# A change to a kernel

A Trainium2 kernel in Tile. Each change is traced through the code before it is run; then its result is given, and at the end why.

## The inputs

From the reference program:

~~~python
D_MODEL = 1024
BATCH = 1
SEQ = 256
DEPTH = 2
D_MIX = D_MODEL
D_FF = 2816
NORM_EPS = 1e-6
CONV_W = 4
A_WIDTH = 384
A_HEADS = 6
A_HEAD_DIM = A_WIDTH // A_HEADS
LRU_C = 8.0
B_WIDTH = 384
B_HEADS = 6
B_HEAD_DIM = B_WIDTH // B_HEADS
B_GROUPS = 2
B_STATE = 128
B_CHUNK = 128
B_CONV_DIM = B_WIDTH + 2 * B_GROUPS * B_STATE
B_IN = B_WIDTH + B_CONV_DIM + B_HEADS
C_WIDTH = 256
C_GROUPS = 4
C_GROUP_DIM = C_WIDTH // C_GROUPS
C_CHUNK = 128
IN_COLS = 2 * A_WIDTH + B_IN + 2 * C_WIDTH
DEPTH_2 = 1
SSM_WIDTH = D_MODEL // 2
SSM_GROUP = 16
SSM_GROUPS = SSM_WIDTH // SSM_GROUP
SSM_STATE = 64
DT_MIN = 1e-3
DT_MAX = 1e-1
CONV_CH = D_MODEL // 2
CONV_K = 3
HEAD_DIM = 64
N_HEADS = (D_MODEL // 2) // HEAD_DIM
N_KV_HEADS = 2
GQA = N_HEADS // N_KV_HEADS
ATTN_WIDTH = N_HEADS * HEAD_DIM
KV_WIDTH = N_KV_HEADS * HEAD_DIM
CMP_BLOCK = 32
SEL_BLOCK = 64
N_SELECT = 16
WINDOW = 512
CMP_HIDDEN = 256
Q_CHUNK = 64
FORCE_SCORE = 1e4
NSA_BRANCHES = 3
MIX_BRANCHES = 3
RMS_EPS = 1e-6
def setup_inputs(seed=0):
    out = dict(first_inputs(seed))
    for name, value in second_inputs(seed + 1).items():
        if name != "x":
            out[name + "_2"] = value
    return out
def setup_inputs(seed=0):
    import zlib
    import numpy as np
    out = dict(_drawn_inputs(seed))
    spreads = {}
    factors = {'lru_b_r': 26.412,
     'lru_b_i': 8.0,
     'sgu_ln_g': 3.511,
     'sgu_ln_b': 8.0,
     'mix_norm_g_2': 5.507,
     'ssm_lam_re_2': 200.0,
     'q_norm_g_2': 64.0,
     'k_norm_g_2': 64.0,
     'cmp_pe_2': 49.232,
     'ffn_norm_g_2': 45.578,
     'ssm_lam_im_2': 64.0,
     'ssm_b_re_2': 64.0,
     'ssm_b_im_2': 64.0,
     'ssm_c_re_2': 64.0,
     'ssm_c_im_2': 64.0,
     'ssm_d_2': 4.507,
     'ssm_log_dt_2': 64.0,
     'ssm_w_glu_2': 3.823,
     'cmp_w1_2': 4.454,
     'cmp_w2_2': 4.01}
    for name, (base, spread) in spreads.items():
        noise = np.random.default_rng([zlib.crc32(name.encode()), seed]).standard_normal(out[name].shape)
        drawn = base * np.exp(spread * noise) if base else spread * noise
        out[name] = jnp.asarray(drawn.astype(out[name].dtype))
    for name, factor in factors.items():
        out[name] = (out[name] * factor).astype(out[name].dtype)
    return out
~~~

## The kernel

This version passes the check below. Parts that the changes do not touch are left out, as marked.

~~~python
import numpy as np
from contextlib import ExitStack
import concourse.bacc as bacc
import concourse.bass as bass
import concourse.tile as tile
from concourse import mybir as _mybir
from concourse.bass_utils import run_bass_kernel_spmd
F32 = _mybir.dt.float32
F32R = _mybir.dt.float32r
BF16 = _mybir.dt.bfloat16
I32 = _mybir.dt.int32
AF = _mybir.ActivationFunctionType
# ... lines 13 to 15 left out
S = 256
# ... lines 17 to 24 left out
class Feeder:
# ... lines 26 to 29 left out
        self.raw, self.hl = {}, {}
# ... lines 31 to 42 left out
        t = self.pool.tile([128, 2048], F32, tag="raw", bufs=self.RAW, name="raw")
# ... lines 44 to 46 left out
        self.raw[self.loaded] = v
        self.loaded += 1
    def _split(self, low=True):
        nc = self.nc
        i, (a0, a1, c0, c1) = self.units[self.split]
        raw = self.raw[i][:, a0:a1, c0:c1]
# ... lines 53 to 59 left out
        self.owed.append((l, raw, h, i, end))
# ... lines 61 to 64 left out
        for l, raw, h, i, end in self.owed:
# ... lines 66 to 91 left out
def chunk(w, k0, nk, *ranges, ua=None, uc=None):
    parts, at = [], 0
    for c0, n in ranges:
        parts.append((at, cols(w, k0, nk, c0, n)))
# ... lines 96 to 99 left out
def ffn_specs(w_gu, w_down, cuts=(4, 4)):
    out = [chunk(w_gu, sum(cuts[:i]), n, (0, 256), (FF, 256), ua=2) for i, n in enumerate(cuts)]
    for j in range(256, FF, 256):
        out.append(chunk(w_gu, 0, KT, (j, 256), uc=128))
        out.append(chunk(w_gu, 0, KT, (FF + j, 256), uc=128))
    for half in range(2):
        for k in range(0, FT, 4):
            out.append(chunk(w_down, k, min(4, FT - k), (half * 512, 512), ua=2))
    return out
class Net:
# ... lines 110 to 112 left out
        self.wp = ctx.enter_context(tc.tile_pool(name="weights", bufs=1))
        self.act = ctx.enter_context(tc.tile_pool(name="act", bufs=1))
        self.tiny = ctx.enter_context(tc.tile_pool(name="tiny", bufs=2))
        self.ps = ctx.enter_context(tc.tile_pool(name="ps", bufs=1, space=bass.MemoryType.PSUM))
    def mm(self, name="mm"):
        return self.ps.tile([128, 512], F32, tag="mm", bufs=4, name=name)
    def tr(self, name="tr"):
        return self.ps.tile([128, 512], F32, tag="tr", bufs=3, name=name)
    def mm3(self, ps, a, b, start, stop):
        mm = self.nc.tensor.matmul
        mm(ps, a[0], b[0], start=start, stop=False)
        mm(ps, a[0], b[1], start=False, stop=False)
        mm(ps, a[1], b[0], start=False, stop=stop)
    def fm(self, ps, x, w=None, c0=0):
# ... lines 127 to 131 left out
    def fm_sum(self, out):
        nc = self.nc
        wh, wl = self.feed.get()
        nk = wh.shape[1]
        p = self.mm()
        for k in range(nk):
            if k == 0:
                nc.tensor.matmul(p, wh[:, k, :], self.xx[:, k, :], start=True, stop=False)
            nc.tensor.matmul(p[:, :S], wl[:, k, :], self.xh[:, k, :], start=False, stop=False)
            if k:
                nc.tensor.matmul(p, wh[:, k, :], self.xx[:, k, :], start=False, stop=k == nk - 1)
        nc.scalar.activation(out, p[:, S:], AF.Copy)
        nc.vector.tensor_tensor(out, p[:, :S], out, op=OP.add)
# ... lines 145 to 156 left out
    def tm(self, ps, x, nk, last=0, between=None, steps=()):
# ... lines 158 to 192 left out
        def T(k):
            k = "rs_%s%s" % (k, shape[1:])
            return self.tiny.tile(shape, F32, tag=k, name=k)
# ... lines 196 to 219 left out
        raw = self.act.tile([16, 128], F32, name="g1raw")
# ... lines 221 to 231 left out
        ps = self.tr()
# ... lines 233 to 237 left out
    def col_params(self, name, rows, head=None):
        nc = self.nc
        raw = self.act.tile([128, D], F32, tag="junk", bufs=1, name="prow")[:, :128]
        nc.vector.memset(raw, 0.0)
        at, where = 0, {}
# ... lines 243 to 252 left out
        yield
        ps = self.tr()
# ... lines 255 to 257 left out
        yield t, where
    def turn(self, t):
        self.turned = []
        for k0 in (0, 4):
# ... lines 262 to 265 left out
            self.turned.append(ps)
# ... lines 267 to 270 left out
        at = [(self.turned[k // 4][:, k % 4 * 128:k % 4 * 128 + 128], k) for k in ks]
# ... lines 272 to 276 left out
    def enter(self, next_g):
        nc, feed = self.nc, self.feed
        x = (self.xh, self.xl)
        ps = [self.mm() for _ in range(2)]
# ... lines 281 to 285 left out
        if self.first:
# ... lines 287 to 293 left out
            for i in range(4):
                if i:
                    us.append(feed.take(1)[0])
# ... lines 297 to 332 left out
        ps = self.tr()
# ... lines 334 to 337 left out
    def times_r(self, out, ps, n=2):
        self.nc.vector.tensor_tensor(out.rearrange("p (a t) -> p a t", a=n), ps.rearrange("p (a t) -> p a t", a=n),
                                     self.rb[:, None, :].to_broadcast([128, n, S]), op=OP.mult)
# ... lines 341 to 395 left out
        ps = [self.mm() for _ in range(2)]
# ... lines 397 to 402 left out
        ps = [self.mm() for _ in range(2)]
# ... lines 404 to 407 left out
        ps = [[self.mm() for _ in range(2)] for _ in range(2)]
# ... lines 409 to 442 left out
    def ffn(self, next_g, post, scale, during=None):
        nc, tc = self.nc, self.tc
        with tc.tile_pool(name="hid", bufs=1) as hp:
# ... lines 446 to 449 left out
            def T(name):
                return hp.tile([128, 512], F32, tag=name, bufs=2, name=name)
# ... lines 452 to 459 left out
            for j in range(2, FT, 2):
                sg, hf = T("sg"), T("hf")
                for p in (sg, hf):
                    for o in range(2):
                        self.fm_sum(p[:, o * S:(o + 1) * S])
# ... lines 465 to 468 left out
                    if p is (hf if j == 2 else sg):
                        self.times_r(sg, sg)
# ... lines 471 to 484 left out
    def s5_params(self, p, pool, dram):
# ... lines 486 to 507 left out
        def T(shape, name, bufs=1):
            return sp_.tile(shape, F32, tag=name, bufs=bufs, name=name)
        raw = [T([128, 16, 16], "braw%d" % e) for e in range(2)]
# ... lines 511 to 522 left out
        for _ in range(4):
            yield
        cols_, at = next(gen)
# ... lines 526 to 531 left out
        yield
        V.tensor_tensor(mag, lre, dt, op=OP.mult)
        self.exp(mag, mag)
        yield
# ... lines 536 to 550 left out
        yield
# ... lines 552 to 564 left out
        yield
# ... lines 566 to 583 left out
        yield
# ... lines 585 to 592 left out
        for i in range(3):
            kl.append(power(kl[-1], "k"))
            lam.append(power(lam[-1], "l"))
# ... lines 596 to 606 left out
        yield
        db = [dram.tile([128, 4, 2, 4, 128], F32, name=k) for k in ("dram_b", "dram_c")]
        db.append(dram.tile([128, 4, 4, 128], F32, name="dram_d"))
# ... lines 610 to 623 left out
        for q in range(5):
            if q < 4:
                times(V, ts[2], ts[3], bw[q % 2], raw, kl[q], False)
            if not q:
                yield
            else:
# ... lines 630 to 655 left out
                if q < 4:
                    yield
            if q < 4:
                times(G, ts[0], ts[1], cw[1 + q % 2], cc, lam[q], True)
                G.dma_start(db[1][:, q].rearrange("p e J n -> p (e J n)"), flat(cw[1 + q % 2]))
                yield
# ... lines 662 to 674 left out
    def s5(self, p, uT, sp):
# ... lines 676 to 682 left out
        yield
        def t4(name, bufs=1):
# ... lines 685 to 703 left out
            t1, t2, t3, t4_ = t4("t1"), t4("t2"), t4("t3"), t4("t4")
            G.tensor_tensor(t3, bi, c, op=OP.mult)
            G.tensor_tensor(t4_, br, s, op=OP.mult)
            V.tensor_tensor(t1, br, c, op=OP.mult)
            V.tensor_tensor(t2, bi, s, op=OP.mult)
            V.tensor_tensor(t1, t1, t2, op=OP.add)
            V.tensor_tensor(t3, t3, t4_, op=OP.subtract)
            for g in (t1, t3):
                for jj in range(4):
                    m = p["m4"][:, 4 * J + jj:4 * J + jj + 1].to_broadcast([128, 64])
                    V.tensor_tensor_scan(g[:, jj, :], m, g[:, jj, :], 0.0, op0=OP.mult, op1=OP.add)
            gr, gi = t1, t3
            hr, hi, t5, t6 = t4("hr", 2), t4("hi", 2), t4("t2"), t4("t4")
            G.tensor_tensor(hi, gr, s, op=OP.mult)
            G.tensor_tensor(t6, gi, c, op=OP.mult)
            V.tensor_tensor(hr, gr, c, op=OP.mult)
            V.tensor_tensor(t5, gi, s, op=OP.mult)
            V.tensor_tensor(hr, hr, t5, op=OP.subtract)
            V.tensor_tensor(hi, hi, t6, op=OP.add)
            return hr, hi
        def outputs(J, h):
            ps = self.tr()
            for lag in range(4):
                PE.matmul(ps[:, lag * 64:256], dT[:, lag, J, :], uT[:, J, 0:4 - lag, :].rearrange("p i k -> p (i k)"),
                          start=lag == 0, stop=False)
            for i in range(4):
                for jj in range(4):
                    sl = slice(32 * jj, 32 * jj + 32)
                    for e in range(2):
                        PE.matmul(ps[sl, i * 64 + 1:i * 64 + 64], cT[:, i, e, J, sl], h[e][:, jj, :63],
                                  start=False, stop=i == 3 and e == 1, tile_position=(0, 32 * jj))
            A.activation(uT[:, J].rearrange("p i k -> p (i k)"), ps[:, :S], AF.Copy)
        um = [masked(0)]
        yield
        h = {}
        for J in range(6):
            if J > 1:
                outputs(J - 2, h.pop(J - 2))
            if J < 4:
                h[J] = states(J)
            yield
    def heads(self, p, d, pool):
        nc = self.nc
        V, A, PE = nc.vector, nc.scalar, nc.tensor
        def T(shape, name, bufs=1):
            return pool.tile(shape, F32, tag=name, bufs=bufs, name=name)
        kz = [[q[:, 512:].rearrange("p (h t) -> p h t", h=2) for q in d["qq"]],
              [T([128, 2, S], "kT%d" % i) for i in range(2)]]
        for k in kz:
            for half in range(2):
                nc.gpsimd.memset(k[half], 0.0)
        ss = T([128, 2, 12], "ss")
        def squares(key, at):
            junk = self.act.tile([128, D], F32, tag="junk", bufs=1, name="junk")
            for t in range(2):
                n = d[key][t].shape[-1]
                sq = junk[:, t * 512:t * 512 + n]
                A.activation(sq, d[key][t], AF.Square)
                V.tensor_reduce(ss[:, t, at:at + n // 64], sq.rearrange("p (h d) -> p h d", d=64), axis=AX.X, op=OP.add)
        squares("q", 0)
        yield
        squares("ks", 8)
        squares("kw", 10)
        d["g"] = g = T([128, 2, 24], "g")
        for t in range(2):
            A.activation(g[:, t, :], d["gates"][t], AF.Tanh, scale=0.5)
        r, _ = self.rsqrt(ss, 1.0 / 64)
        V.tensor_scalar(g, g, 0.5, 0.5, op0=OP.mult, op1=OP.add)
        gq = T([128, 1], "gq")
        V.tensor_scalar(gq, p["q_norm"][:, 0:1], 0.125, None, op0=OP.mult)
        for t in range(2):
            q3 = d["q"][t].rearrange("p (h d) -> p h d", d=64)
            V.tensor_tensor(q3, q3, r[:, t, 0:8, None].to_broadcast([128, 8, 64]), op=OP.mult)
        kn = {}
        for i, kk in enumerate(("ks", "kw")):
            for t in range(2):
                kn[i, t] = T([128, 2, 2, 64], "kn", 2)
                k3 = d[kk][t].rearrange("p (h d) -> p h d", d=64)
                for dup in range(2):
                    V.tensor_tensor(kn[i, t][:, :, dup, :], k3,
# ... lines 784 to 789 stand in the diff
                    ps = self.tr()
                    for j in range(4):
                        PE.transpose(ps[:, j * 128:(j + 1) * 128], d["q"][t][:, j * 128:(j + 1) * 128], self.ident)
                    A.activation(qT[:, :, t * 128:(t + 1) * 128], ps.rearrange("p (j t) -> p j t", j=4), AF.Copy,
                                 scale=gq)
            ps = self.tr()
            for t in range(2):
                for h in range(2):
                    c = h * 256 + t * 128
                    PE.transpose(ps[:, c:c + 128], kn[i, t][:, h].rearrange("p a d -> p (a d)"), self.ident)
            for half in range(2):
                sl = slice(half * 64, half * 64 + 64)
                A.activation(kz[i][half][sl].rearrange("p h t -> p (h t)"), ps[sl], AF.Copy,
                             scale=p["k_norm"][sl, i + 1:i + 2])
            d["kT", i] = kz[i]
        yield
    def compressed(self, p, d, T, tr32):
        nc = self.nc
        V, G, A, PE = nc.vector, nc.gpsimd, nc.scalar, nc.tensor
        w2 = T([128, 2, 2, 64], "w2")
        G.dma_start(w2, self.io["cmp_w2_2"][0].rearrange("w (m p) d -> p w m d", p=128))
        R = []
        for i in range(2):
            ps = self.tr()
            PE.matmul(ps[:, :S], self.swap, d["kv"][i], start=True, stop=True)
            rf = self.act.tile([128, D], F32, tag="junk", bufs=1, name="rf")
            rf = rf[:, :256].rearrange("p (i h c) -> p i h c", i=16, h=2)
            pe = p["pe"][:, 16 * i:16 * i + 16, None]
            for h in range(2):
                for par in range(2):
                    sl = slice(par * 64, par * 64 + 64)
                    src = d["kv"][i] if h == par else ps[:, :S]
                    V.tensor_tensor(rf[sl, :, h, :],
                                    src[sl].rearrange("p (c i b) -> p b i c", c=8, b=2)[:, par],
                                    pe[sl].to_broadcast([64, 16, 8]), op=OP.add)
            r = tr32([128, 16, 32], "r%d" % i)
            self.split(r[:, :, 0:16], r[:, :, 16:32], rf.rearrange("p i h c -> p i (h c)"))
            R.append(r)
        yield
        hid = T([128, 2, 2, 16], "hid")
        sums = []
        def hidden(i):
            ps = self.tr()
            for m in range(2):
                PE.matmul(ps[:, m * 16:(m + 1) * 16], sums[i][0:32, m * 128:(m + 1) * 128], self.both,
                          start=True, stop=True)
            V.tensor_copy(hid[:, i].rearrange("p m c -> p (m c)"), ps[:, :32])
        for i in range(2):
            for part in range(2):
                ps = self.tr()
                for k in range(8 * part, 8 * part + 8):
                    if k % 4 == 0:
                        w = self.feed.get()
                    for a in range(2):
# ... lines 844 to 856 stand in the diff
        V.tensor_tensor(h2, hc, hc, op=OP.mult)
        V.tensor_scalar(h2, h2, 0.044715, 1.0, op0=OP.mult, op1=OP.add)
        V.tensor_tensor(h2, h2, hc, op=OP.mult)
        A.activation(h2, h2, AF.Tanh, scale=float(np.sqrt(2.0 / np.pi)))
        V.scalar_tensor_tensor(h2, h2, 1.0, hc, op0=OP.add, op1=OP.mult)
        V.tensor_scalar(hc, h2, 0.5, None, op0=OP.mult)
        yield
        ps = self.tr()
        for i in range(2):
            for m in range(2):
                PE.matmul(ps[0:16, i * 64:(i + 1) * 64], hid[:, i, m, :], w2[:, i, m, :],
                          start=m == 0, stop=m == 1)
        kv = T([16, 2, 64], "ckv")
        V.tensor_copy(kv.rearrange("p a d -> p (a d)"), ps[0:16, :128])
        sk = T([16, 1], "sk")
        junk = self.act.tile([128, D], F32, tag="junk", bufs=1, name="junk")
        A.activation(junk[0:16, 0:64], kv[:, 0, :], AF.Square, accum_out=sk)
        rk, _ = self.rsqrt(sk, 1.0 / 64)
        kd = T([16, 2, 64], "kd")
        for dup in range(2):
# ... lines 877 to 882 stand in the diff
        PE.matmul(ps[0:64, 64:128], self.csel, kv[:, 1, :], start=True, stop=True)
        for b in range(2):
            sl = slice(b * 64, b * 64 + 64)
            A.activation(kcT[sl, :, b, :], ps[sl, 0:16].rearrange("p (h c) -> p h c", h=2), AF.Copy,
                         scale=p["k_norm"][sl, 0:1])
        vb = T([64, 8, 64], "vb")
        V.tensor_tensor(vb, ps[0:64, None, 64:128].to_broadcast([64, 8, 64]),
                        self.cblk[:, :, None].to_broadcast([64, 8, 64]), op=OP.mult)
        yield
        ps = self.tr()
        for t in range(2):
            for j in range(4):
                c = t * 64 + j * 16
                PE.matmul(ps[:, c:c + 16], d["qT"][:, j, t * 128:(t + 1) * 128],
                          kcT[:, j // 2].rearrange("p b c -> p (b c)"), start=True, stop=True)
        s = T([128, 2, 8, 8], "cs")
        m, z = T([128, 2, 8], "cmx"), T([128, 2, 8], "cz")
        bc = [128, 2, 8, 8]
        for t in range(2):
            V.tensor_tensor(s[:, t], ps[:, t * 64:t * 64 + 64].rearrange("p (h c) -> p h c", h=8),
                            self.cmask[:, t, None, :].to_broadcast(bc[:1] + bc[2:]), op=OP.add)
        V.tensor_reduce(m, s, axis=AX.X, op=OP.max)
        V.tensor_scalar(m, m, -1e29, None, op0=OP.max)
        V.tensor_tensor(s, s, m[:, :, :, None].to_broadcast(bc), op=OP.subtract)
        A.activation(s, s, AF.Exp)
        V.tensor_reduce(z, s, axis=AX.X, op=OP.add)
        V.tensor_scalar(z, z, 1e-30, None, op0=OP.max)
        V.reciprocal(z, z)
        V.tensor_tensor(z, z, d["g"].rearrange("p t (h b) -> p t h b", b=3)[:, :, :, 0], op=OP.mult)
        V.tensor_tensor(s, s, z[:, :, :, None].to_broadcast(bc), op=OP.mult)
        yield
        ps = self.tr()
        for t in range(2):
            PE.transpose(ps[0:64, t * 128:(t + 1) * 128], s[:, t].rearrange("p h c -> p (h c)"), self.ident)
        pT = T([128, 256], "sums")[0:64, :]
        V.tensor_copy(pT, ps[0:64, :256])
        yield
        for t in range(2):
            ps = self.tr()
            PE.matmul(ps, pT[:, t * 128:(t + 1) * 128], vb.rearrange("p h d -> p (h d)"), start=True, stop=True)
            V.tensor_tensor(d["o"][t], d["o"][t], ps, op=OP.add)
        yield
    def attention(self, d, T):
        nc = self.nc
        V, A, PE = nc.vector, nc.scalar, nc.tensor
        d["o"] = [self.act.tile([128, D], F32, tag="xs", bufs=2, name="o")[:, :512] for _ in range(2)]
        groups = []
        for i in range(2):
            for t in range(2):
                per = 4 // (t + 1)
                hs = [list(range(b + c, min(b + c + 2 * per, 8), 2)) for b in range(2)
                      for c in range(0, 8, 2 * per)]
                groups += [(i, t, h, n == 0, n == len(hs) - 1) for n, h in enumerate(hs)]
        def scores(i, t, hs):
            nk = t + 1
            ps = self.tr()
            for n, h in enumerate(hs):
                c = n * nk * 128
                PE.matmul(ps[:, c:c + nk * 128], d["qT"][:, h // 2, t * 128:(t + 1) * 128],
                          d["kT", i][h % 2][:, h // 4, :nk * 128], start=True, stop=False)
                PE.matmul(ps[:, c + t * 128:c + t * 128 + 128], self.identb, self.below,
                          start=False, stop=True)
            m = T([128, 4], "m", 2)
            V.tensor_reduce(m[:, :len(hs)], ps.rearrange("p (h k) -> p h k", h=len(hs)), axis=AX.X, op=OP.max,
                            negate=True)
            e = T([128, 512], "e", 2)
            z = d["z", i, t]
            for n, h in enumerate(hs):
                c = slice(n * nk * 128, (n + 1) * nk * 128)
                A.activation(e[:, c], ps[:, c], AF.Exp, bias=m[:, n:n + 1], accum_out=z[:, h:h + 1])
            return e
        def turn(e, n):
            pt = self.tr()
            for q in range(4):
                PE.transpose(pt[:, q * 128:(q + 1) * 128], e[:, q * 128:(q + 1) * 128], self.ident)
            eT = T([128, 512], "eT", 2)
            if n % 2:
                V.tensor_copy(eT, pt)
            else:
                A.activation(eT, pt, AF.Copy)
            return eT
        def values(eT, i, t, hs, first, last):
            nk = t + 1
            if first:
                d["po"] = self.ps.tile([128, 512], F32, tag="po", bufs=1, name="po")
            po = d["po"]
            for n, h in enumerate(hs):
                for k in range(nk):
                    c = (n * nk + k) * 128
                    PE.matmul(po[:, h * 64:h * 64 + 64], eT[:, c:c + 128],
                              d["vs" if i == 0 else "vw"][k][:, (h // 4) * 64:(h // 4) * 64 + 64],
                              start=k == 0, stop=k == nk - 1)
            if not last:
                return
            z = d["z", i, t]
            V.tensor_scalar(z, z, 1e-30, None, op0=OP.max)
            V.reciprocal(z, z)
            V.tensor_tensor(z, z, d["g"][:, t, :].rearrange("p (h b) -> p h b", b=3)[:, :, 1 + i], op=OP.mult)
            p3, o3 = (a.rearrange("p (h d) -> p h d", d=64) for a in (po, d["o"][t]))
            zb = z[:, :, None].to_broadcast([128, 8, 64])
            if i == 0:
                V.tensor_tensor(o3, p3, zb, op=OP.mult)
            else:
                ot = self.act.tile([128, D], F32, tag="junk", bufs=1, name="ot")[:, :512]
                V.tensor_tensor(ot.rearrange("p (h d) -> p h d", d=64), p3, zb, op=OP.mult)
                V.tensor_tensor(d["o"][t], d["o"][t], ot, op=OP.add)
        es, ets = {}, {}
        for n in range(len(groups) + 2):
            if n >= 2:
                values(ets.pop(n - 2), *groups[n - 2])
            if 1 <= n <= len(groups):
                ets[n - 1] = turn(es.pop(n - 1), n)
            if n < len(groups):
                i, t, hs, first, _ = groups[n]
                if first:
                    d["z", i, t] = T([128, 8], "z", 2)
                es[n] = scores(i, t, hs)
            yield
    def block2(self, p, next_g):
# ... lines 1002 to 1009 left out
        def fm_pair(src=None):
            ps = self.mm()
            w = feed.get() if src else None
            for o in range(2):
                self.fm(ps[:, o * S:(o + 1) * S], src or x, w, o * 128 if src else 0)
            return ps
# ... lines 1016 to 1020 left out
        with ExitStack() as ctx:
# ... lines 1022 to 1027 left out
            with ExitStack() as inner:
# ... lines 1029 to 1031 left out
                        V.tensor_tensor(uT[:, 2 * o + a].rearrange("p i k -> p k i"),
                                        r3(ps)[:, a].rearrange("p (k i) -> p k i", i=4),
                                        self.rb.rearrange("p (k i) -> p k i", i=4), op=OP.mult)
                pq = self.enter(next_g)
                next(s5)
                d["q"], d["qq"] = [], []
                for t in range(2):
                    q = self.act.tile([128, D], F32, tag="xs", bufs=2, name="q")
                    A.activation(q[:, :512], pq[t], AF.Copy, scale=self.r[:, t:t + 1])
                    d["qq"].append(q)
                    d["q"].append(q[:, :512])
                heads = self.heads(p, d, bp)
                ps = fm_pair()
                self.bcast_r()
                next(heads)
                put_u(0, ps)
                put_u(1, fm_pair())
                next(s5)
                ps = fm_pair()
                kv = bp.tile([128, 2, S], F32, name="kv")
                self.times_r(kv.rearrange("p a t -> p (a t)"), ps)
                d["kv"] = [kv[:, i, :] for i in range(2)]
                background.append(s5)
                tick()
                def keys(name, n):
                    pk = [self.mm() for _ in range(2)]
                    self.tm([q[:, :n] for q in pk], x, KT)
                    out = []
                    for t in range(2):
                        k = bp.tile([128, n], F32, name="%s%d" % (name, t))
                        A.activation(k, pk[t][:, :n], AF.Copy, scale=self.r[:, t:t + 1])
                        out.append(k)
                    return out
                ks = keys("ks", 256)
                tick()
                kw = keys("kw", 280)
                for name, k in (("s", ks), ("w", kw)):
                    d["k" + name] = [q[:, 0:128] for q in k]
                    d["v" + name] = [q[:, 128:256] for q in k]
                d["gates"] = [q[:, 256:280] for q in kw]
                tick()
                next(heads)
                background.append(heads)
                rb2 = bp.tile([128, S], F32, name="rb2")
                V.tensor_tensor(rb2, self.rb, self.rb, op=OP.mult)
                def conv_in(n):
                    cx = ring()
                    V.tensor_tensor(r3(cx), r3(fm_pair()), rb2[:, None, :].to_broadcast([128, 2, S]), op=OP.mult)
                    tick(n)
                    V.tensor_tensor(cx, cx, fm_pair(), op=OP.mult)
                    tick(n)
                    pb = fm_pair()
                    tick(n)
                    return cx, pb
                cx, pb = conv_in(1)
                for g in (s5, heads):
                    for _ in g:
                        pass
                background.clear()
            feed.help("PP-")
            np_ = pool("nsa")
            def T(shape, name, bufs=1):
                return np_.tile(shape, F32, tag=name, bufs=bufs, name=name)
            def tr32(shape, name):
                return np_.tile(shape, F32R, tag=name, bufs=1, name=name)
            conv, ysp = ([tr32([128, 4, S], k + a) for a in "hl"] for k in ("cv", "y"))
            acc = T([128, KT, S], "acc")
            def conv_out(c, cx, pb):
                cz = r3(ring())
                for o in range(2):
                    j = 2 * c + o
                    self.conv(cz[:, o, :], cx[:, o * S:(o + 1) * S],
                              lambda k: p["conv_w_2"][:, k * 4 + j:k * 4 + j + 1], None, 3)
                G.tensor_tensor(cz, cz, self.rb[:, None, :].to_broadcast([128, 2, S]), op=OP.mult)
                V.tensor_tensor(cz, cz, r3(pb), op=OP.mult)
                self.split(conv[0][:, 2 * c:2 * c + 2, :], conv[1][:, 2 * c:2 * c + 2, :], cz)
            conv_out(0, cx, pb)
            A.activation(uT, uT, AF.Gelu_apprx_tanh)
            for j in range(4):
                h, l = (a[:, j, :].rearrange("p (k i) -> p i k", i=4) for a in ysp)
# ... lines 1112 to 1124 stand in the diff
                ts, t0 = ring(), ring()
                pl, ps = fm_pair(ysp), fm_pair(ysp)
                A.activation(ts, ps, AF.Tanh, scale=0.5)
                V.scalar_tensor_tensor(t0, ts, 1.0, pl, op0=OP.add, op1=OP.mult)
# ... lines 1129 to 1135 stand in the diff
                V.scalar_tensor_tensor(pair(acc, o), pair(acc, o), 0.5, t0, op0=OP.mult, op1=OP.add)
                if o % 2:
# ... lines 1138 to 1144 stand in the diff
                if o == 1:
                    osp = [tr32([128, 4, S], "y" + a) for a in "hl"]
                    for j in range(0, 4, 2):
                        ps = self.tr()
                        for i in (j, j + 1):
                            for t in range(2):
                                c = (i - j) * 256 + t * 128
                                PE.transpose(ps[:, c:c + 128], d["o"][t][:, i * 128:(i + 1) * 128], self.ident)
                        self.split(*(q[:, j:j + 2, :].rearrange("p a t -> p (a t)") for q in osp), ps)
                    feed.help("-")
            mh, ml = self.xh, self.xl
            def residual(o, to):
                ac = pair(acc, o)
                V.tensor_tensor(ac, ac, to, op=OP.add)
                h, l = (q[:, 2 * o:2 * o + 2, :] for q in (mh, ml))
                A.activation(h, r3(ac), AF.Copy, scale=0.5)
                V.scalar_tensor_tensor(l, r3(ac), 0.5, h.bitcast(F32), op0=OP.mult, op1=OP.subtract)
            last = None
            for o in range(4):
                to = ring()
                V.scalar_tensor_tensor(to, tgs[o], 1.0, fm_pair(osp), op0=OP.add, op1=OP.mult)
                if last is not None:
                    residual(o - 1, last)
                last = to
            residual(3, last)
            def add(ps, t, half):
                cs = slice(half * 512, half * 512 + 512)
                V.tensor_tensor(self.x[t][:, cs], self.x[t][:, cs], ps, op=OP.add)
            self.out_proj((mh, ml), range(KT), add, lambda ps, t, half: None, lambda t: None)
        self.ffn(None, None, 1.0)
    def softplus(self, out, x, sign):
        nc = self.nc
        shape = list(x.shape)
        def tmp(n):
            return self.tiny.tile(shape, F32, tag="sp_%s%s" % (n, shape[1:]), bufs=1, name="sp_" + n)
        e, z, z2, q, m = (tmp(n) for n in ("e", "z", "w", "q", "m"))
        nc.scalar.activation(e, x, AF.Abs)
        nc.scalar.activation(e, e, AF.Exp, scale=-1.0)
        nc.vector.tensor_scalar(m, x, sign, 0.0, op0=OP.mult, op1=OP.max)
        nc.vector.tensor_scalar(z, e, 2.0, None, op0=OP.add)
        nc.vector.reciprocal(z, z)
        nc.vector.tensor_tensor(z, z, e, op=OP.mult)
        nc.vector.tensor_tensor(z2, z, z, op=OP.mult)
        nc.vector.tensor_scalar(q, z2, 1.0 / 17.0, None, op0=OP.mult)
        for k in (15, 13, 11, 9, 7, 5, 3):
            nc.vector.scalar_tensor_tensor(q, q, 1.0 / k, z2, op0=OP.add, op1=OP.mult)
        nc.vector.scalar_tensor_tensor(q, q, 1.0, z, op0=OP.add, op1=OP.mult)
        nc.vector.scalar_tensor_tensor(out, q, 2.0, m, op0=OP.mult, op1=OP.add)
    def exp(self, out, x):
        V = self.nc.vector
        shape = list(x.shape)
        n, r, q = (self.tiny.tile(shape, F32, tag="ex_" + k, bufs=1, name="ex_" + k) for k in "nrq")
        i = self.tiny.tile(shape, I32, tag="ex_i", bufs=1, name="ex_i")
        V.tensor_scalar(r, x, 88.0, -87.0, op0=OP.min, op1=OP.max)
        V.tensor_scalar(n, r, 1.0 / np.log(2.0), BIG, op0=OP.mult, op1=OP.add)
        V.tensor_scalar(n, n, BIG, None, op0=OP.subtract)
        V.scalar_tensor_tensor(r, n, -0.693359375, r, op0=OP.mult, op1=OP.add)
        V.scalar_tensor_tensor(r, n, 0.693359375 - np.log(2.0), r, op0=OP.mult, op1=OP.add)
        V.tensor_scalar(q, r, 1.0 / 5040, None, op0=OP.mult)
        for c in (720, 120, 24, 6, 2, 1):
            V.scalar_tensor_tensor(q, q, 1.0 / c, r, op0=OP.add, op1=OP.mult)
        V.tensor_scalar(i, n, 127.0, 2.0 ** 23, op0=OP.add, op1=OP.mult)
        V.scalar_tensor_tensor(out, q, 1.0, i.bitcast(F32), op0=OP.add, op1=OP.mult)
    def conv(self, out, ps, w, b, taps):
        nc = self.nc
        if b is None:
            nc.vector.tensor_scalar(out, ps, w(taps - 1), None, op0=OP.mult)
        else:
            nc.scalar.activation(out, ps, AF.Identity, scale=w(taps - 1), bias=b)
        for lag in range(1, taps):
            nc.vector.scalar_tensor_tensor(out[:, lag:], ps[:, :S - lag], w(taps - 1 - lag),
                                           out[:, lag:], op0=OP.mult, op1=OP.add)
    def consts(self):
        nc, c = self.nc, self.const
        self.triu = c.tile([128, 128], F32, name="triu")
        nc.gpsimd.memset(self.triu, 1.0)
        nc.gpsimd.affine_select(self.triu, self.triu, pattern=[[1, 128]], compare_op=OP.is_ge,
                                fill=0.0, base=0, channel_multiplier=-1)
        self.ones = c.tile([128, 128], F32, name="ones")
        nc.gpsimd.memset(self.ones, 1.0)
        self.identb = c.tile([128, 128], BF16, name="identb")
        nc.vector.tensor_copy(self.identb, self.ident)
        self.above = c.tile([128, 128], BF16, name="above")
        nc.gpsimd.memset(self.above, 0.0)
        nc.gpsimd.affine_select(self.above, self.above, pattern=[[1, 128]], compare_op=OP.is_ge,
                                fill=-1e30, base=0, channel_multiplier=-1)
# ... lines 1231 to 1266 left out
    def layer_params(self, p, l):
# ... lines 1268 to 1272 left out
        rows.append(("ssd_conv_w", io["ssd_conv_w"][l].rearrange("k (a p) -> (k a) p", p=128)))
        rows.append(("lru_conv_w", io["lru_conv_w"][l].rearrange("k (a p) -> (k a) p", p=128)))
        rows.append(("sgu_b_s", io["sgu_b_s"][l]))
# ... lines 1276 to 1290 left out
        for _ in range(6):
            yield
        t, at = next(gen)
# ... lines 1294 to 1300 left out
        yield
# ... lines 1302 to 1304 left out
        yield
        ps = self.tr()
# ... lines 1307 to 1312 left out
        yield
# ... lines 1314 to 1317 left out
    def _mixer(self, p, next_g, post, mp):
# ... lines 1319 to 1321 left out
        def T(shape, name, bufs=1):
            return mp.tile(shape, F32, tag=name, bufs=bufs, name=name)
        def fm_pair(n=2, between=None):
            ps = self.mm()
            for o in range(n):
                self.fm(ps[:, o * S:(o + 1) * S], x)
                if o == 0 and between is not None:
                    between()
            return ps
# ... lines 1331 to 1351 left out
        def conv_pair(c, ps):
            xr = T([128, 512], "xr", 2)
            self.times_r(xr, ps)
# ... lines 1355 to 1365 left out
        ps = fm_pair(between=self.bcast_r)
# ... lines 1367 to 1369 left out
        def sums():
# ... lines 1371 to 1386 left out
        self.tm([q[:, :390] for q in puv], x, KT, steps=(
            sums, lambda: decays(0, 0), lambda: decays(0, 3), lambda: decays(1, 0)))
# ... lines 1389 to 1400 left out
        ps = fm_pair()
# ... lines 1402 to 1409 left out
        ps = fm_pair()
# ... lines 1411 to 1436 left out
        ps = fm_pair(between=mix)
# ... lines 1438 to 1451 left out
        def inputs(t):
# ... lines 1453 to 1456 left out
            xdt.append(T([128, 6, 64], "xdt%d" % t))
            V.tensor_tensor(xdt[t], p3, dt[:, t, :, None].to_broadcast([128, 6, 64]), op=OP.mult)
            xd.append(T([128, 6, 64], "xd%d" % t))
            V.tensor_tensor(xd[t], p3, p["ssd_d"][:, :, None].to_broadcast([128, 6, 64]), op=OP.mult)
        ps = fm_pair(between=lambda: inputs(0))
# ... lines 1462 to 1474 left out
        ps = fm_pair(between=turned)
        self.times_r(flat(gg[:, 0:2, :]), ps)
        ps = fm_pair(1)
# ... lines 1478 to 1481 left out
        self.times_r(gg[:, 2, :], ps[:, :S], 1)
# ... lines 1483 to 1540 left out
def mixer_specs(w_in, w_out):
    out = [chunk(w_in, k, 4, (768, 384), (2048, 128), ua=2) for k in (0, 4)]
    out.append(chunk(w_in, 0, KT, (384, 256), uc=128))
    out += [chunk(w_in, k, 4, (2176, 390), ua=2) for k in (0, 4)]
    for ranges in ([(640, 128), (1152, 128)], [(1280, 256)], [(1536, 256)], [(1792, 256)], [(0, 256)]):
        out.append(chunk(w_in, 0, KT, *ranges, uc=128))
    out.append(chunk(w_in, 0, KT, (256, 128)))
# ... lines 1548 to 1571 left out
def kern(tc, io, out):
    with ExitStack() as ctx:
# ... lines 1574 to 1596 left out
        dram = ctx.enter_context(tc.tile_pool(name="dram", bufs=1, space=bass.MemoryType.DRAM))
        def during():
            n.consts2()
            yield
            yield from n.s5_params(p2, b2, dram)
# ... lines 1602 to 1615 left out
~~~

## The check

Each version is built for the chip and then run in the instruction-level simulator with its race detector on. The run must end, and the outputs must be finite and agree with the reference within bounds. A version can fail by a data race, a semaphore race, a deadlock, NaN or inf, wrong values, a read of memory that it has not written, or a refusal by the build. The simulator fills memory that was never written with NaN and refuses most reads of bytes that still belong to an earlier tile. Tile gives a tile its slot at its first write; tiles of one tag take their slots in the order in which the code first writes them, while other ready work may be reordered; a deadlock over slots is found when the kernel is built. The race detector takes semaphore waits and drains, with what follows from them, as order. Queue order serves between TensorE's matmuls and transposes, except in the row-tile case below; on another engine it does not order a compute instruction's write after an earlier compute instruction's read, whatever the distance. It also counts as data races, when nothing orders them, two engines on one PSUM bank and 32-partition quadrant, reads included; two matmuls from different row tiles of one tiling mode into one bank and quadrant; and two Pool instructions in which different Q7 cores both read or both write the same 16 partitions, the cores being counted from each operand's start partition. A wait on an engine's compute instruction covers its earlier compute instructions. Most reads of SBUF or PSUM bytes last written under another tensor's name are refused, padding included.

## Change 1, to the kernel above

~~~diff
--- before.py
+++ after.py
@@ -784,6 +784,7 @@
                                     r[:, t, 8 + 2 * i:10 + 2 * i, None].to_broadcast([128, 2, 64]), op=OP.mult)
             yield
             if i == 0:
+                yield
                 qT = self.act.tile([128, D], F32, tag="postg", bufs=1, name="qT")
                 d["qT"] = qT = qT.rearrange("p (j t) -> p j t", j=4)
                 for t in range(2):
@@ -844,13 +845,14 @@
                         PE.matmul(ps[0:32, 0:256], R[i][:, k, :], w[a][:, k % 4, :], start=k % 8 + a == 0,
                                   stop=k % 8 + a == 8)
                 if part == 0:
-                    if i:
-                        hidden(0)
                     sums.append(T([128, 256], "sums"))
                     V.tensor_copy(sums[i][0:32, :], ps[0:32, 0:256])
                 else:
                     V.tensor_tensor(sums[i][0:32, :], sums[i][0:32, :], ps[0:32, 0:256], op=OP.add)
+                    if i:
+                        hidden(0)
                 yield
+        yield
         hidden(1)
         yield
         h2, hc = T([128, 64], "h2"), hid.rearrange("p a b c -> p (a b c)")
@@ -877,6 +879,7 @@
             V.tensor_scalar(kd[:, dup, :], kv[:, 0, :], rk, None, op0=OP.mult)
         kcT = T([128, 2, 2, 8], "kcT")
         G.memset(kcT, 0.0)
+        yield
         yield
         ps = self.tr()
         PE.transpose(ps[:, 0:16], kd.rearrange("p a d -> p (a d)"), self.ident[0:16, 0:16])
@@ -1112,13 +1115,15 @@
                 self.split(h, l, uT[:, j])
             background[:] = [self.attention(d, T), self.compressed(p, d, T, tr32)]
             cx, pb = conv_in(1)
-            def tanh_gate(ps):
+            def tanh_gate():
                 tg = T([128, 512], "tg", 4)
-                self.times_r(tg, ps)
+                for o in range(2):
+                    self.fm_sum(tg[:, o * S:(o + 1) * S])
+                self.times_r(tg, tg)
                 A.activation(tg, tg, AF.Tanh, scale=0.5)
                 return tg
             for o in range(4):
-                tg = tanh_gate(fm_pair())
+                tg = tanh_gate()
                 tick()
                 if o == 0:
                     conv_out(1, cx, pb)
@@ -1129,7 +1134,7 @@
                 V.scalar_tensor_tensor(pair(acc, o), tg, 1.0, t0, op0=OP.add, op1=OP.mult)
                 tick()
             for o in range(4):
-                tg = tanh_gate(fm_pair())
+                tg = tanh_gate()
                 tick()
                 t0 = ring()
                 V.scalar_tensor_tensor(t0, tg, 1.0, fm_pair(conv), op0=OP.add, op1=OP.mult)
@@ -1138,7 +1143,7 @@
                     tick()
             tgs = []
             for o in range(4):
-                tgs.append(tanh_gate(fm_pair()))
+                tgs.append(tanh_gate())
                 if o == 0:
                     while background:
                         tick()
~~~

### Trace

1. The hunks in order.
 - heads: one more `yield` before `qT` (act tag "postg", bufs 1).
 - compressed: `hidden(0)` moves from i=1, part 0 (before `sums.append`) to i=1, part 1 (after the add). It touches tag "sums", PSUM tag "tr" and `hid`.
 - compressed: a `yield` before `hidden(1)` and another after `G.memset(kcT, 0.0)`.
 - block2: `tanh_gate` takes no argument and calls `self.fm_sum` twice into halves of `tg`, then `self.times_r(tg, tg)`. It touches tags "mm" and "tg" and the feed. Three call sites change with it.

2. The heads yield. Could `qT` be read before it exists? Its readers are in attention and compressed, both created after `for g in (s5, heads): for _ in g: pass`, which drains heads. `r`, `kn` and `gq` live across the extra yield. `kn` has bufs 2: kn[0,0] and kn[0,1] are written before the yield, and kn[1,0] is written only after the i=0 transposes in code order. Heads makes no `feed.get()`, so the weight order does not move. The drain line closes this.

3. Feed order under the changed ticks. The units arrive in a fixed order, so a moved `get` would take the wrong weights. In compressed the gets sit in the four (i, part) steps, two each at k%4==0. Both added yields come after the last of them, and no yield is added before. Attention prints no get. In the main line `fm_pair()` ran two `fm` calls with `w=None`. The new gate runs two `fm_sum`, each with one `wh, wl = self.feed.get()`, with the tick still after them. The body of `fm` is left out; with `w=None` and c0=0 for both halves, one 128-column unit per half is the reading that fits. Order and count then agree.

4. `fm_sum` in block2. Per half: k=0 writes all 512 columns of p with start=True, then `wl` onto `p[:, :S]`; k=1 to 7 accumulate both, and the last carries stop. The first matmul covers and clears the whole bank, and no second group opens there. Columns 0..255 get wh·xh + wl·xh and columns 256..511 get wh·xl, provided `xx` is xh beside xl. That layout is in left-out lines, but `nc.vector.tensor_tensor(out, p[:, :S], out, op=OP.add)` needs it for ffn as well. These are the three products that `mm3` forms. Between `self.enter` and the last gate nothing overwrites `self.xh` and `self.xl`; `residual` writes them after it.

5. Operands and sync there. ScalarE reads `p[:, S:]` and writes the tg half; VectorE then reads `p[:, :S]` and that half. The Trainium skill's PSUM page makes two engines on one bank and quadrant an error even for reads; here VectorE needs ScalarE's output, so the two reads are ordered. VectorE has one PSUM input, which that page allows. `times_r(tg, tg)` works in place over the same indices, with tg in SBUF and fp32; tg is fully written by both halves first.

6. Slots of "mm" (4). At o=0 `pb` holds one until `conv_out(1, cx, pb)`; the gate takes two in turn, each freed by its own add. Then come `pl` and `ps`. No evacuation waits for a later mm tile. "tg" has 4: the third loop keeps four in `tgs`, taking slots that the second loop's accumulations have released. Sufficient.

7. The "sums" tag. `T(shape, name, bufs=1)` gives one slot. Before: sums[0] was read by hidden(0), then sums[1] first written. Now at i=1, part 0 `V.tensor_copy(sums[i][0:32, :], ps[0:32, 0:256])` must wait for sums[0]'s release, and its last readers, the hidden(0) matmuls, come one step later in the code. Is that a cycle?

8. Follow what hidden(0) needs. Its matmuls read sums[0] (complete since i=0, part 1), `self.both`, and write a new tr tile. They read nothing of sums[1]. The only way back to the copy is through tr, 3 slots. Call p0 and p1 the accumulators of i=1. p0 stays held, because its reader is the waiting copy. An attention step may then take pt and a scores tile; pt leaves by a copy into eT, scores by reduce and exp into m and e, none touching sums. p1 takes one freed slot and is held by the add, which waits for the copy. hidden(0) stands next in tag order with no yield between, and the third slot comes free from attention. Two held plus one is exactly 3.

9. Then the hidden(0) matmuls finish, sums[0] is released, the copy runs, p0 frees, the add runs, p1 frees. So the graph has no cycle if slots come from a free pool and later ready VectorE work may go ahead of the waiting copy. Both are how Tile works: first writes are ordered only inside a tag, and slots are taken from the free ones. A fixed rotation would put p1 on p0's slot in some interleavings and close a loop; a free pool does not. The weights for part 1 go to PE alone and hold nothing that waits for the copy.

10. Values there: sums[0] is intact until its release, which depends on every accessor. `hid[:, 0]` and `hid[:, 1]` are both written before `h2`. hidden(1) reads sums[1] after the add. `pT`, also tag "sums", is written after hidden(1). Same numbers.

11. Remaining yields. Compressed adds into `d["o"]` later than before. Attention has 2+4 groups for i=0, so both o tiles are first written by step 7 of its 14; a later add is safer. `while background: tick()` at o==0 of the third loop drains everything before the osp transposes at o==1. kcT, kd and kv have one slot each and no other writer across the added yield.

12. Weighing: no value, race or uninitialised read was found. The riskiest access is the first write of sums[1] while sums[0] still has a reader to come; three tr slots with two held leave one for hidden(0), and release on all accessors keeps the bytes right. A build-time slot deadlock is the main residual risk; a pass is forecast.

Verdict before the run: it passes the check (chance of passing: 62 in 100).

### Result

The version deadlocked.

~~~text
DeadlockException: Deadlock detected!
Tile sums_11184 (needed by I-11185, InstTensorCopy from kernel.py::849) is waiting for a slot of tag 'sums' (without tag= or offset=, a tile's tag is its name) of pool 'nsa' (bufs=1); all of that tag's slots are held by sums_10968.
Tile raw_11204 (needed by I-11205, InstDMACopy from kernel.py::46) is waiting for a slot of tag 'raw' (without tag= or offset=, a tile's tag is its name) of pool 'weights' (bufs=3); all of that tag's slots are held by raw_11057, raw_11085, raw_11162.
Tile tr_11285 (needed by I-11292, InstMatmult from kernel.py::845) is waiting for a slot of tag 'tr' (without tag= or offset=, a tile's tag is its name) of pool 'ps' (bufs=3); all of that tag's slots are held by tr_11157, tr_11268, tr_11275.
If the tiles on a line above must be live at the same time, raise bufs= for their tag or give some of them another tag.
  line 1617, in kernel: with tile.TileContext(nc) as tc:
~~~

## Trying a fix

The message sets I-11185, the copy at line 849 that first writes sums[1] (sums_11184), waiting for the single slot held by sums[0] (sums_10968). The change moved `hidden(0)`, the last reader of sums[0], behind the add of i=1, part 1. Its PSUM tile follows part 1's accumulator tr_11285 in tag order. That accumulator waits too: tr_11157 is part 0's, held for the copy; by the numbering tr_11268 and tr_11275 are attention's pt and scores tiles. Likely their readers, and those of the three raw tiles, stand behind the waiting VectorE copy, so steps 8 and 9 relied on reordering that did not come. The copy must not depend on a later reader. Borrowing "vb", idle until after `hidden(1)`, keeps the move and needs no second "sums" slot.

~~~diff
--- before.py
+++ after.py
@@ -846,5 +846,5 @@
                                   stop=k % 8 + a == 8)
                 if part == 0:
-                    sums.append(T([128, 256], "sums"))
+                    sums.append(T([128, 256], ("sums", "vb")[i]))
                     V.tensor_copy(sums[i][0:32, :], ps[0:32, 0:256])
                 else:
@@ -889,5 +889,5 @@
             A.activation(kcT[sl, :, b, :], ps[sl, 0:16].rearrange("p (h c) -> p h c", h=2), AF.Copy,
                          scale=p["k_norm"][sl, 0:1])
-        vb = T([64, 8, 64], "vb")
+        vb = T([128, 8, 64], "vb")[0:64]
         V.tensor_tensor(vb, ps[0:64, None, 64:128].to_broadcast([64, 8, 64]),
                         self.cblk[:, :, None].to_broadcast([64, 8, 64]), op=OP.mult)
~~~

The two sums now have different slots, so the copy runs as soon as part 0's matmuls end, and the accumulator is freed without `hidden(0)`. "vb" is 2 KiB per partition against 1 KiB needed, so the pool should not grow. The real `vb` is written after both readers of sums[1], and pT after those of sums[0]; neither wait points forward. The risk left is a second fault in the gates' `fm_sum` calls, whose feed units are in left-out lines. Chance of passing: 80 in 100.

The patched version passed the check.

The run shows that a slot for sums[1] apart from that of sums[0] is enough to end the deadlock; the patched version was not run on a chip. The patch cures the fault and keeps the moved `hidden(0)`. The borrowed slot makes `vb` wait for `hidden(1)`, whose result it needs anyway. That the held accumulators and raw tiles stood behind the VectorE copy stays a reading resting partly on left-out lines; the pass does not separate it from others.

## Why change 1 failed

A one-slot tag cannot be rewritten before its earlier tile's last reader is done, and that reader must not need a slot that the waiting write keeps held, be it directly or through work that does not get past it. The rule comes from the message and the code. Before the change, `hidden(0)` stood above `sums.append`, so nothing that it needed came after the copy.

On a chip. The build stops while the instructions are being ordered, so no program exists and nothing reaches a chip.

The trace in hindsight. Steps 7 and 8 reached the right lines, and the third "tr" holder was counted, but step 9 closed the suspicion: "Both are how Tile works". It assumed that attention's `V.tensor_reduce`, and its `pt` copy where that is on VectorE, must go ahead of the waiting `tensor_copy`. The rule says only that ready work may be reordered.

Step 8's "the third slot comes free from attention" rests on the same assumption. One attention step takes both `pt` and a `scores` tile, which with part 0's accumulator fill the tag. "Two held plus one is exactly 3" therefore never comes about, and step 12 repeats the count with "three tr slots with two held leave one for hidden(0)". Step 9's "a free pool does not" falls with it: the message shows the three slots held and the loop closed.

Step 9's "hold nothing that waits for the copy" also left the Feeder's "raw" tiles untested. The printed order sufficed to show the risk: `bufs=1`, sums[1] written one step above `hidden(0)`, `bufs=3` for "tr", and attention in the same `background` list.

To carry over. When a change moves the last reader of a tile below the write that is to take its slot, count the slots of every other tag that reader needs, with the interleaved generators' tiles held, and under `tc.manual_schedule()` do not rely on later work on the same engine overtaking the blocked write.
